# A change to a kernel

A Trainium2 kernel in Tile. Each change is traced through the code before it is run; then its result is given, and at the end why.

## The inputs

From the reference program:

~~~python
D_MODEL = 1024
BATCH = 1
SEQ = 1024
DEPTH = 1
DEC_BATCH = 8
DEC_SEQ = 16
PAST_LEN = 1024
CHUNK = 64
Q_BLOCK = 128
N_HEADS = 4
HEAD_DIM = 64
V_DIM = 2 * HEAD_DIM
ATTN_WIDTH = N_HEADS * V_DIM
CONV_WIDTH = D_MODEL - ATTN_WIDTH
MIX_WIDTH = ATTN_WIDTH + CONV_WIDTH
CONV_K = 31
QK_COLS = N_HEADS * 2 * HEAD_DIM
IN_COLS = 2 * QK_COLS + ATTN_WIDTH + 2 * CONV_WIDTH
D_FF = 4 * D_MODEL
N_MEM = 256
MEM_HEADS = 4
MEM_HEAD_DIM = 128
MEM_WIDTH = MEM_HEADS * MEM_HEAD_DIM
N_BUCKETS = 32
MAX_DISTANCE = 128
EPS = 1e-6
NEG_INF = -1e30
kernel_name = 'hybrid_diffattn_conformer_stream_step'
_drawn_inputs = setup_inputs
def setup_inputs(seed: int = 0) -> dict:
    key = jax.random.key(seed)
    ks = jax.random.split(key, 40)
    def nrm(k, shape, scale):
        return jax.random.normal(k, shape, jnp.float32) * scale
    def gain(k, shape):
        return 1.0 + 0.05 * jax.random.normal(k, shape, jnp.float32)
    return {
        'x_prompt': nrm(ks[0], (BATCH, SEQ, D_MODEL), 1.0),
        'x_sample': nrm(ks[1], (DEC_BATCH, DEC_SEQ, D_MODEL), 1.0),
        'cache_k': nrm(ks[2], (DEPTH, DEC_BATCH, PAST_LEN, N_HEADS, 2, HEAD_DIM), 1.0),
        'cache_v': nrm(ks[3], (DEPTH, DEC_BATCH, PAST_LEN, N_HEADS, V_DIM), 1.0),
        'cache_conv': nrm(ks[4], (DEPTH, DEC_BATCH, CONV_K - 1, CONV_WIDTH), 0.5),
        'cache_mem_k': nrm(ks[5], (DEPTH, DEC_BATCH, N_MEM, MEM_HEADS, MEM_HEAD_DIM), 1.0),
        'cache_mem_v': nrm(ks[6], (DEPTH, DEC_BATCH, N_MEM, MEM_HEADS, MEM_HEAD_DIM), 1.0),
        'mem_prompt': nrm(ks[7], (BATCH, N_MEM, D_MODEL), 1.0),
        'rel_table': nrm(ks[8], (N_BUCKETS, N_HEADS), 0.5),
        'g_mix': gain(ks[9], (DEPTH, D_MODEL)),
        'w_in': nrm(ks[10], (DEPTH, D_MODEL, IN_COLS), D_MODEL ** -0.5),
        'g_q': gain(ks[11], (DEPTH, HEAD_DIM)),
        'g_k': gain(ks[12], (DEPTH, HEAD_DIM)),
        'lam_vec': nrm(ks[13], (DEPTH, 4, HEAD_DIM), 0.1),
        'g_sub': gain(ks[14], (DEPTH, V_DIM)),
        'w_conv': nrm(ks[15], (DEPTH, CONV_K, CONV_WIDTH), CONV_K ** -0.5),
        'b_conv': nrm(ks[16], (DEPTH, CONV_WIDTH), 0.02),
        'ln_g': gain(ks[17], (DEPTH, CONV_WIDTH)),
        'ln_b': nrm(ks[18], (DEPTH, CONV_WIDTH), 0.02),
        'w_out': nrm(ks[19], (DEPTH, MIX_WIDTH, D_MODEL), MIX_WIDTH ** -0.5),
        'g_cross': gain(ks[20], (DEPTH, D_MODEL)),
        'g_mem': gain(ks[21], (DEPTH, D_MODEL)),
        'w_mq': nrm(ks[22], (DEPTH, D_MODEL, MEM_WIDTH), D_MODEL ** -0.5),
        'w_mk': nrm(ks[23], (DEPTH, D_MODEL, MEM_WIDTH), D_MODEL ** -0.5),
        'w_mv': nrm(ks[24], (DEPTH, D_MODEL, MEM_WIDTH), D_MODEL ** -0.5),
        'g_mq': gain(ks[25], (DEPTH, MEM_HEAD_DIM)),
        'g_mk': gain(ks[26], (DEPTH, MEM_HEAD_DIM)),
        'w_mo': nrm(ks[27], (DEPTH, MEM_WIDTH, D_MODEL), MEM_WIDTH ** -0.5),
        'g_ffn': gain(ks[28], (DEPTH, D_MODEL)),
        'w_ff1': nrm(ks[29], (DEPTH, D_MODEL, D_FF), D_MODEL ** -0.5),
        'w_ff2': nrm(ks[30], (DEPTH, D_FF, D_MODEL), D_FF ** -0.5),
    }
def setup_inputs(seed=0):
    import zlib
    import numpy as np
    out = dict(_drawn_inputs(seed))
    spreads = {}
    factors = {'lam_vec': 7.027, 'b_conv': 3.875, 'ln_b': 7.834, 'g_cross': 8.0, 'g_mq': 8.0}
    for name, (base, spread) in spreads.items():
        noise = np.random.default_rng([zlib.crc32(name.encode()), seed]).standard_normal(out[name].shape)
        drawn = base * np.exp(spread * noise) if base else spread * noise
        out[name] = __import__('jax').numpy.asarray(drawn.astype(out[name].dtype))
    for name, factor in factors.items():
        out[name] = (out[name] * factor).astype(out[name].dtype)
    return out
~~~

## The kernel

This version passes the check below. Parts that the changes do not touch are left out, as marked.

~~~python
# ... lines 1 to 5 stand in the diff
from concourse.masks import make_identity
from concourse._compat import with_exitstack
F32 = mybir.dt.float32
R32 = mybir.dt.float32r
AF = mybir.ActivationFunctionType
ALU = mybir.AluOpType
AX = mybir.AxisListType
PSUM = bass.MemoryType.PSUM
DRAM = bass.MemoryType.DRAM
P = 128
D = 1024
KT = D // P
NT = 9
NH = 4
EPS = 1e-6
# ... lines 21 to 23 left out
    (-255, -91, 15), (-90, -64, 14), (-63, -46, 13), (-45, -32, 12), (-31, -23, 11),
    (-22, -16, 10), (-15, -12, 9), (-11, -8, 8), (-7, -7, 7), (-6, -6, 6), (-5, -5, 5),
    (-4, -4, 4), (-3, -3, 3), (-2, -2, 2), (-1, -1, 1), (0, 0, 0), (1, 1, 17), (2, 2, 18),
    (3, 3, 19), (4, 4, 20), (5, 5, 21), (6, 6, 22), (7, 7, 23), (8, 11, 24), (12, 15, 25),
    (16, 22, 26), (23, 31, 27), (32, 45, 28), (46, 63, 29), (64, 90, 30), (91, 127, 31),
# ... lines 29 to 36 stand in the diff
def kernel_body(
    ctx: ExitStack, tc: tile.TileContext,
    x_prompt, x_sample, cache_k, cache_v, cache_conv, cache_mem_k, cache_mem_v, mem_prompt,
    rel_table, g_mix, w_in, g_q, g_k, lam_vec, g_sub, w_conv, b_conv, ln_g, ln_b, w_out,
    g_cross, g_mem, w_mq, w_mk, w_mv, g_mq, g_mk, w_mo, g_ffn, w_ff1, w_ff2,
    y_prompt, y_sample, k_prompt, v_prompt, conv_prompt, mem_k_prompt, mem_v_prompt,
    k_sample, v_sample, conv_sample,
):
    nc = tc.nc
    act, dve, pool, pe, sp = nc.scalar, nc.vector, nc.gpsimd, nc.tensor, nc.sync
    xf = [x_prompt[0, t * P:(t + 1) * P, :] for t in range(8)]
    xf.append(x_sample.rearrange("b t d -> (b t) d"))
    yf = [y_prompt[0, t * P:(t + 1) * P, :] for t in range(8)]
    yf.append(y_sample.rearrange("b t d -> (b t) d"))
    kf = [k_prompt[0, 0, t * P:(t + 1) * P].rearrange("t h m d -> t h (m d)") for t in range(8)]
    kf.append(k_sample[0].rearrange("b t h m d -> (b t) h (m d)"))
    vf = [v_prompt[0, 0, t * P:(t + 1) * P] for t in range(8)]
    vf.append(v_sample[0].rearrange("b t h e -> (b t) h e"))
    cst = ctx.enter_context(tc.tile_pool(name="cst", bufs=1))
    dram = ctx.enter_context(tc.tile_pool(name="dram", bufs=1, space=DRAM))
    wpool = ctx.enter_context(tc.tile_pool(name="wpool", bufs=WB))
    rpool = ctx.enter_context(tc.tile_pool(name="rpool", bufs=RB))
    small = ctx.enter_context(tc.tile_pool(name="small", bufs=4))
    def sm(w, tag, bufs=None):
# ... lines 61 to 68 stand in the diff
        raw = rpool.tile([P, 512], F32, name=name + "r", tag="r")
        for dst, src in dst_srcs:
            sp.dma_start(dst(raw), src)
        act.copy(u[:, 0, :n], raw[:, :n])
        nsplit[0] += 1
# ... lines 74 to 81 stand in the diff
        pe.matmul(out, ll, rh, start=False, stop=last)
    def split(dst_h, dst_l, ps, scale=None):
        if scale is None:
            act.copy(dst_h, ps)
            dve.tensor_sub(dst_l, ps, f32(dst_h))
        else:
            act.activation(dst_h, ps, AF.Copy, scale=scale)
            dve.scalar_tensor_tensor(out=dst_l, in0=ps, scalar=scale, in1=f32(dst_h),
# ... lines 90 to 95 stand in the diff
    ident = cst.tile([P, P], F32, name="ident")
    make_identity(nc, ident)
    neghalf = cst.tile([P, 8], F32, name="neghalf")
# ... lines 99 to 112 stand in the diff
    def load_x(t):
        xt = wk.tile([P, D], F32, name=f"x_{t}", tag="big", bufs=3)
        sp.dma_start(xt, xf[t])
        return xt
    xs = [load_x(t) for t in range(3)]
    NROW = 48
    NC_ = {}
    rows = wk.tile([P, 512], F32, name="rows", tag="zn", bufs=4)[:NROW, :P]
    r0 = 0
    for nm, src, n in (("g_mix", g_mix, 8), ("g_cross", g_cross, 8), ("g_mem", g_mem, 8),
                       ("g_ffn", g_ffn, 8), ("b_conv", b_conv, 4), ("ln_g", ln_g, 4),
                       ("ln_b", ln_b, 4), ("g_sub", g_sub, 1), ("g_mq", g_mq, 1)):
        sp.dma_start(rows[r0:r0 + n, :], src[0].rearrange("(k p) -> k p", p=P))
        NC_[nm] = r0
        r0 += n
    for nm, src in (("g_q", g_q), ("g_k", g_k)):
        NC_[nm] = r0
        for j in range(2):
            sp.dma_start(rows[r0:r0 + 1, j * 64:(j + 1) * 64], src)
        r0 += 1
    cols = cst.tile([P, NROW], F32, name="cols")
# ... lines 134 to 136 left out
    def col(nm, k=0):
        j = NC_[nm] + k
        return cols[:, j:j + 1]
    hT = [[None, None] for _ in range(3)]
    def norm_transpose(g):
        for j in range(3):
            t = 3 * g + j
            xt = xs[t]
            scr = rpool.tile([P, 512], F32, name=f"xs_{t}", tag="r")
            ms2 = sm(2, "msx2")
            for q in range(2):
                act.activation(scr, xt[:, q * 512:(q + 1) * 512], AF.Square, scale=1.0 / 32, accum_out=ms2[:, q:q + 1])
            ms = sm(1, "ms")
            pool.tensor_scalar(ms, ms2[:, 0:1], ms2[:, 1:2], EPS, op0=ALU.add, op1=ALU.add)
            rs = sm(1, "rs")
            rpow(rs, ms, 1)
            dve.tensor_scalar_mul(xt, xt, rs)
        for half in range(2):
            hT[g][half] = hp_.tile([P, 2, 4, 384], R32, name=f"h{g}_{half}", tag="hT")
            for kk in range(4):
                k = half * 4 + kk
                ps = bank("xT")
                for j in range(3):
                    pe.transpose(ps[:, j * P:(j + 1) * P], xs[3 * g + j][:, k * P:(k + 1) * P], ident)
# ... lines 161 to 228 stand in the diff
    for c in range(4):
# ... lines 230 to 236 stand in the diff
    dve.tensor_scalar_mul(gq, col("g_q"), -0.125)
    gqk = cst.tile([P, 1], F32, name="gqk")
    dve.tensor_mul(gqk, gq, col("g_k"))
    gmkb = cst.tile([P, P], F32, name="gmkb")
    sp.dma_start(gmkb, g_mk[0].partition_broadcast(P))
    lamb = wk.tile([P, 512], F32, name="lamb", tag="zn", bufs=4)[:, :256].rearrange("p (a d) -> p a d", a=4)
    sp.dma_start(lamb.rearrange("p a d -> p (a d)"),
                 lam_vec[0].rearrange("a d -> (a d)").partition_broadcast(P))
    lamp = wk.tile([P, 512], F32, name="lamp", tag="zn", bufs=4)[:, :128].rearrange("p (a d) -> p a d", a=2)
    dve.tensor_mul(lamp, lamb[:, 0::2, :], lamb[:, 1::2, :])
# ... lines 247 to 252 stand in the diff
    tabT = wk.tile([P, 512], F32, name="tabT", tag="zn", bufs=4)[:NH, :32]
    sp.dma_start(tabT, rel_table.rearrange("b h -> h b"))
    diag = wk.tile([P, 512], F32, name="diag", tag="zn", bufs=4)[:NH, :NDIAG]
    for lo, hi, b in BUCKETS:
        pool.tensor_copy(diag[:, lo + 255:hi + 256],
                         tabT[:, b:b + 1].broadcast_to([NH, hi - lo + 1]))
    dve.tensor_scalar(diag, diag, tabT[:, FAR:FAR + 1], -1.0, op0=ALU.subtract, op1=ALU.mult)
    ddiag = dram.tile([NH, NDIAG], F32, name="ddiag")
    sp.dma_start(ddiag, diag)
    brev = wk.tile([P, NH, 256], F32, name="brev", tag="big", bufs=3)
# ... lines 263 to 265 left out
    flip = wk.tile([P, 512], F32, name="flip", tag="zn", bufs=4)[:, :P]
# ... lines 267 to 269 left out
    bias = wk.tile([P, NH, 256], F32, name="bias", tag="big", bufs=3)
    dbias = dram.tile([16, NH, 256], F32, name="dbias")
# ... lines 272 to 282 left out
    selo = cst.tile([P, NH, 16], F32, name="selo")
# ... lines 284 to 295 left out
    mrow = wk.tile([P, 512], F32, name="mrow", tag="zn", bufs=4)[:, :64].rearrange("p (h q) -> p h q", h=NH)
    pool.memset(mrow, 0.0)
    pool.affine_select(out=mrow, in_=mrow, pattern=[[-32, NH], [-1, 16]], compare_op=ALU.not_equal, fill=1.0,
                       base=0, channel_multiplier=1)
    m0 = sm(1, "m0", 1)
# ... lines 301 to 378 stand in the diff
                dve.bn_aggr(out=mv, in_=st)
                ve = sm(1, "ve")
                pool.tensor_scalar_add(ve, mv[:, 1:2], EPS)
                rs = sm(1, "vrs")
                rpow(rs, ve, 1)
                x_ = wl.tile([P, 512], F32, name=f"xn{t}", tag="xn", bufs=3)
                dve.tensor_scalar(x_, ps, mv[:, 0:1], rs, op0=ALU.subtract, op1=ALU.mult)
                xn.append(x_)
                yield
            for ct in range(4):
                ps = bk("kT", f"cvT{g}_{ct}")
# ... lines 390 to 397 stand in the diff
                yield
    biasm, kSs, vss, qrs = {}, {}, {}, {}
    def load_bias(h):
        b = wk.tile([P, 512], F32, name=f"biasm{h}", tag="biasm", bufs=1)
        pool.memset(b[:, 0:256], 0.0)
        sp.dma_start(b[:, 256:512], dbm[:, h, :])
        biasm[h] = b
    def load_half(wi, h, c):
        r = wk.tile([P, 4, 2, 2, 64], F32, name=f"r{wi}_{h}_{c}", tag="rq", bufs=2)
        sp.dma_start(r.rearrange("p t m b d -> p t (m b d)"),
                     dq[wi][c * 512:(c + 1) * 512, h * 256:(h + 1) * 256].rearrange("(t p) c -> p t c", p=P))
        return r
    def prep_keys(h, kS, c):
        kr = load_half(1, h, c)
        for tp in range(2):
            ps = bk("tr", f"kst{h}_{c}_{tp}")
# ... lines 414 to 417 left out
            kk = slice(c * 512 + tp * 256, c * 512 + tp * 256 + 256)
# ... lines 419 to 423 left out
        vr = wk.tile([P, 4, P], F32, name=f"vr{h}_{c}", tag="rv", bufs=4)
# ... lines 425 to 427 left out
        ps = bk("tr", f"qst{h}_{pr}")
# ... lines 429 to 435 left out
    def attend(h, i, qs, kS, s0):
# ... lines 437 to 440 left out
        for m in range(2):
            pm = wk.tile([P, 1024], F32, name=f"p{h}_{i}_{m}", tag=f"p{m}", bufs=2 - m)
            mn = 3e38
            for lo, hi in ((0, c0), (c0, nk)):
# ... lines 445 to 451 left out
                add = biasm[h][:, 512 - n:512] if hi == nk else zero.broadcast_to([P, n])
# ... lines 453 to 459 left out
        cc = sm(1, "cc")
# ... lines 461 to 473 left out
    def pair_values(h, pr, wT, vs, s0):
# ... lines 475 to 487 left out
        ms = sm(2, "ms2")
# ... lines 489 to 519 left out
    def prompt_rest(h, i, st):
        pr = i // 2
        if i % 2 == 0:
            st["wT"] = [wk.tile([P, 2, 4, P], F32, name=f"wT{h}_{pr}_{jb}", tag="wT", bufs=4) for jb in range((2 * pr + 1) // 4 + 1)]
# ... lines 524 to 526 left out
    def alternate(a, b):
        live = [a, b]
        while live:
            for it in list(live):
                try:
                    next(it)
                except StopIteration:
                    live.remove(it)
                    continue
                yield
    def prompt_stream():
        st = {}
        prev = None
        for h in range(NH):
            for i in range(8):
                new = prompt_tile(h, i, st)
                if prev is None:
                    yield from new
                else:
                    yield from alternate(new, prev)
                prev = prompt_rest(h, i, st)
        yield from prev
    sx = {}
    def sample_setup():
# ... lines 551 to 562 left out
        for dst, wi, gain in ((q8, 0, gq), (k8, 1, col("g_k"))):
# ... lines 564 to 570 left out
            act.activation(dst.rearrange("p h q -> p (h q)"), ps, AF.Copy, scale=gain)
        r = rpool.tile([P, NH, P], F32, name="n8_2", tag="r")
        sp.dma_start(r.rearrange("p h e -> p (h e)"), dv[8 * P:9 * P, :])
        act.copy(v8[:, 0], r)
        pool.tensor_sub(v8[:, 1], r, f32(v8[:, 0]))
        bd = []
        for j in range(2):
            z = ws.tile([P, 640], F32, name=f"bd{j}", bufs=1)
            pool.memset(z, 0.0)
            bd.append(z)
        sx.update(biass=biass, biasn=biasn, q8=q8, k8=k8, v8=v8, bd=bd)
    def sample_keys(b):
        q8, z = sx["q8"], sx["bd"][b % 2]
        for m in range(2):
            mr = slice(m * 64, m * 64 + 64)
            pool.tensor_copy(z[mr].rearrange("p (h c) -> p h c", c=160)[:, :, m * 16:m * 16 + 16],
                             q8[mr, :, b * 16:(b + 1) * 16])
        zh = [z[:, h * P:(h + 1) * P] for h in range(NH)]
# ... lines 589 to 602 stand in the diff
            init, mn[0] = mn[0], sm(1, "smn", bufs=8)
            add = biass if c else zero.broadcast_to([P, 512])
            dve.tensor_tensor_reduce(out=pm[:, c * 512:(c + 1) * 512], in0=sb, in1=add, scale=1.0, scalar=init,
                                     op0=ALU.add, op1=ALU.min, accum_out=mn[0])
        sx["z", b] = zh
        sx["sc", b] = (pm, mn[0])
    def sample_weights(b):
        biasn, k8 = sx["biasn"], sx["k8"]
        zh = sx["z", b]
        pm, m1 = sx["sc", b]
        sb = bk("acc", f"ss{b}_2")
# ... lines 614 to 617 left out
        dve.tensor_tensor_reduce(out=pm[:, 1024:1152], in0=sb[:, :P], in1=biasn[:, wb:wb + P], scale=1.0,
                                 scalar=m1, op0=ALU.add, op1=ALU.min, accum_out=mn)
        s = sm(1, "ssum")
        act.activation(pm, pm, AF.Exp, bias=mn, scale=-1.0, accum_out=s)
        yield
        r = sm(1, "sr1")
        dve.reciprocal(r, s)
        dve.tensor_mul(r, r, lamcol)
        cm = ws.tile([P, 64], F32, name=f"cm{b}", tag="cm")
        dve.tensor_scalar_mul(cm, selc, r)
        wt = ws.tile([P, 9, 2, 64], R32, name=f"wt{b}", tag="wt", bufs=1)
        for t0, n in ((0, 8), (8, 1)):
            ps = bk("acc", f"wt{b}_{n}")
            for t in range(n):
                pe.matmul(ps[:, t * 64:(t + 1) * 64], pm[:, (t0 + t) * P:(t0 + t + 1) * P], cm, start=True, stop=True)
            split(wt[:, t0:t0 + n, 0, :], wt[:, t0:t0 + n, 1, :], ps[:, :n * 64].rearrange("p (t q) -> p t q", q=64))
            yield
        sx["wt", b] = wt
    def sample_values(b):
        wt, v8 = sx["wt", b], sx["v8"]
        po = bk("acc", f"spo{b}")
# ... lines 639 to 645 stand in the diff
            pe.matmul(po, lw, vh, start=t == 0, stop=False)
            pe.matmul(po, lw, vl, start=False, stop=t == 8)
            if t < 8:
                yield
        raw = ws.tile([P, 512], F32, name=f"raw{b}", tag="half")
        act.copy(raw, po)
        ps = bk("acc", f"so{b}")
        for h in range(NH):
            pe.matmul(ps[:16, h * P:(h + 1) * P], selo[:, h, :], raw[:, h * P:(h + 1) * P], start=True, stop=True)
        o16 = ws.tile([P, 512], F32, name=f"o16_{b}", tag="half")[:16]
        act.copy(o16, ps[:16, :])
        sp.dma_start(mix[8 * P + b * 16:8 * P + (b + 1) * 16, :], o16)
        yield
    def sample_stream():
        sample_setup()
        yield
        yield from sample_keys(0)
        for b in range(8):
            yield from sample_weights(b)
            if b < 7:
                yield from alternate(sample_keys(b + 1), sample_values(b))
            else:
                yield from sample_values(b)
    dmk = dram.tile([256, 512], F32, name="dmk")
    dmv = dram.tile([256, 512], F32, name="dmv")
    def mhalf(name):
        return ws.tile([P, 512], F32, name=name, tag="half")
# ... lines 673 to 681 stand in the diff
                act.activation(mhalf(f"mems{t}_{q}"), xt[:, q * 512:(q + 1) * 512], AF.Square, scale=1.0 / 32,
                               accum_out=ms2[:, q:q + 1])
            ms = sm(1, "msm")
            pool.tensor_scalar(ms, ms2[:, 0:1], ms2[:, 1:2], EPS, op0=ALU.add, op1=ALU.add)
            rs = sm(1, "rsm")
# ... lines 687 to 693 stand in the diff
                pe.transpose(ps[:, t * P:(t + 1) * P], mm_[t][:, k * P:(k + 1) * P], ident)
            split(mh[:, k // 4, 0, k % 4, :], mh[:, k // 4, 1, k % 4, :], ps[:, :256], col("g_mem", k))
            yield
        for which, wsrc in (("k", w_mk), ("v", w_mv)):
            for n in range(2):
                wu = []
                for kk in range(4):
                    src = wsrc[0, kk * 256:(kk + 1) * 256, n * 256:(n + 1) * 256].rearrange("(j p) c -> p j c", j=2)
                    wu.append(load_w([(lambda u: u.rearrange("p (j c) -> p j c", j=2), src)], 512, f"wm{which}{n}_{kk}"))
                    yield
                ps = bk("sc", f"m{which}{n}")
                for t in range(2):
                    for k in range(KT):
                        a = mh[:, k // 4]
                        c = (k % 2) * 256
                        mm3(ps[:, t * 256:(t + 1) * 256], a[:, 0, k % 4, t * P:(t + 1) * P], a[:, 1, k % 4, t * P:(t + 1) * P],
                            wu[k // 2][:, 0, c:c + 256], wu[k // 2][:, 1, c:c + 256], k == 0, k == KT - 1)
                yield
                mo = mhalf(f"m{which}o{n}")
                if which == "k":
                    sq = mhalf(f"mksq{n}")
                    act.activation(sq, ps, AF.Square, scale=1.0 / math.sqrt(P))
                    ms = sm(4, "mms4")
# ... lines 717 to 721 left out
                    rs = sm(4, "mrs4")
                    rpow(rs, ms, 4)
                    for c in range(4):
                        dve.scalar_tensor_tensor(out=mo[:, c * P:(c + 1) * P], in0=ps[:, c * P:(c + 1) * P],
                                                 scalar=rs[:, c:c + 1], in1=gmkb, op0=ALU.mult, op1=ALU.mult)
                else:
                    for t in range(2):
                        act.activation(mo[:, t * 256:(t + 1) * 256], ps[:, t * 256:(t + 1) * 256], AF.Copy, scale=vm[t][1])
# ... lines 730 to 732 left out
                dst = dmk if which == "k" else dmv
                sp.dma_start(dst.rearrange("(t p) c -> p t c", p=P)[:, :, n * 256:(n + 1) * 256], mv_)
                yield
    def weave(*streams):
        live = [[it, n, a, z, 0] for it, n, a, z in streams]
        while live:
            e = min(live, key=lambda e: e[2] + (e[3] - e[2]) * e[4] / e[1])
            e[4] += 1
            try:
                next(e[0])
# ... lines 743 to 753 stand in the diff
    xpool = ctx.enter_context(tc.tile_pool(name="xpool", bufs=9, reuse_waits="tile"))
    pc = ExitStack()
    wk = pc.enter_context(tc.tile_pool(name="wkC", bufs=2, reuse_waits="tile"))
    pps = pc.enter_context(tc.tile_pool(name="ppsC", bufs=1, space=PSUM, reuse_waits="tile"))
    PB.update({"mm": 2, "tr": 2, "sc": 2, "kT": 1, "sx": 1})
    GO = (2, 0, 1)
    def new_group(nm, g, half):
        return (mt if half else hc).tile([P, 2, 4, 384], R32, name=f"{nm}{g}_{half}", tag="hT")
    mkT = wk.tile([P, 2, NH, 256], R32, name="mkT", bufs=1)
    mvs = wk.tile([P, 2, 512], F32, name="mvs", bufs=1)
    def half(name):
        return wk.tile([P, 512], F32, name=name, tag="half", bufs=4)
    def memory_operands():
        for t in range(2):
            mk = half(f"mk{t}")
            sp.dma_start(mk, dmk[t * P:(t + 1) * P, :])
            pt = bk("tr", f"mkt{t}")
# ... lines 771 to 783 left out
    def mixed_attention(g):
        om = []
        for t in range(3 * g, 3 * g + 3):
# ... lines 787 to 789 left out
            if t == 8:
                sq8 = half("sq8")
                act.activation(sq8, o_, AF.Square, scale=1.0 / math.sqrt(P))
                ms = sm(4, "ms4")
                dve.tensor_reduce(out=ms, in_=sq8.rearrange("p (h e) -> p h e", h=NH), axis=AX.X, op=ALU.add)
                pool.tensor_scalar_add(ms, ms, EPS)
                rs = sm(4, "rs4")
# ... lines 797 to 810 left out
        ps = bk("mm", f"pj{t}_{n}")
# ... lines 812 to 815 left out
        for hf in range(2):
# ... lines 817 to 843 left out
    for g in GO:
        for t in range(3 * g, 3 * g + 3):
            proj_add(mT, wo, KT, t, 1)
            ms2 = square_sum(t, half(f"x2s{t}"))
            ms = sm(1, "ms")
# ... lines 849 to 854 left out
    wq = [load_w_plain(w_mq[0, k * P:(k + 1) * P, :], 512, f"wq{k}") for k in range(KT)]
    QS = 128 ** -0.5
    def cross_q(g):
        sc_ = sm(12, "scl", bufs=3)
        raws = []
        for j in range(3):
# ... lines 861 to 864 left out
            sq = half(f"q2s{t}")
            act.activation(sq, ps, AF.Square, scale=1.0 / math.sqrt(P))
            ms = sm(4, "ms4")
            dve.tensor_reduce(out=ms, in_=sq.rearrange("p (h d) -> p h d", h=NH), axis=AX.X, op=ALU.add)
            pool.tensor_scalar(ms, ms, eps2[t], None, op0=ALU.add)
            rs = sm(4, "rs4")
# ... lines 871 to 886 left out
    def cross_scores(g, h, st):
        nj = 3 if g < 2 else 2
        pm = wk.tile([P, 3, 256], F32, name=f"cp{g}_{h}", tag="cp")
        s = sm(3, "cs3")
        for j0_ in range(0, nj, 2):
            j1 = min(j0_ + 2, nj)
            sc = bk("sc", f"cs{g}_{h}_{j0_}").rearrange("p (j k) -> p j k", j=2)
# ... lines 894 to 901 left out
            for j in range(j0_, j1):
                act.activation(pm[:, j, :], sc[:, j - j0_, :], AF.Exp, bias=nb[:, j - j0_:j - j0_ + 1],
                               scale=scl[g][:, 3 * h + j:3 * h + j + 1], accum_out=s[:, j:j + 1])
# ... lines 905 to 909 left out
        st[g, h] = pm
    def cross_values(g, h, st):
# ... lines 912 to 915 left out
        for kt in range(2):
# ... lines 917 to 919 left out
            pT.append(wpool.tile([P, 512], F32, name=f"cpT{g}_{h}_{kt}", tag="w"))
# ... lines 921 to 929 left out
    def cross_prompt_stream():
        st = {}
        prev = iter(())
        for g in GO:
            for h in range(NH):
                yield from alternate(cross_scores(g, h, st), prev)
                prev = cross_values(g, h, st)
        yield from prev
    cx = {}
    def mem_scores(b):
# ... lines 940 to 943 left out
        kr = wpool.tile([P, 2, 512], F32, name=f"mkr{b}", tag="w")
        sp.dma_start(kr, cache_mem_k[0, b].rearrange("(t p) h d -> p t (h d)", p=P))
        sc = bk("sx", f"msc{b}")
        for hp in range(2):
# ... lines 948 to 986 left out
        ps = bk("sx", f"mso{b}")
# ... lines 988 to 997 left out
        ps = bk("sx", "o2sT")
# ... lines 999 to 1008 left out
    for g in (0, 1, 2):
        for t in range(3 * g, 3 * g + 3):
# ... lines 1011 to 1013 left out
            ms = sm(1, "ms")
# ... lines 1015 to 1019 left out
    wk = ctx.enter_context(tc.tile_pool(name="wkF", bufs=2, reuse_waits="tile"))
    pin["p"] = ctx.enter_context(tc.tile_pool(name="ppsF", bufs=8, space=PSUM, reuse_waits="tile"))
    GS = [2] * 16
    j0 = 0
    for gi, G in enumerate(GS):
        hid = {}
        for j in range(j0, j0 + G):
            w1 = []
            for half in range(2):
                src = w_ff1[0, half * 512:(half + 1) * 512, j * P:(j + 1) * P].rearrange("(k p) c -> p k c", p=P)
# ... lines 1030 to 1065 left out
def kernel(**inputs):
# ... lines 1067 to 1073 left out
    for name in _INS:
        a = _np.ascontiguousarray(inputs[name])
        arrays[f"in_{name}_dram"] = a
        args.append(nc.dram_tensor(f"in_{name}_dram", a.shape, _mybir.dt.from_np(a.dtype), kind="ExternalInput").ap())
    for i, (shape, dtype) in enumerate(_OUTS):
        dt = _mybir.dt.from_np(_np.dtype(dtype))
        args.append(nc.dram_tensor(f"out_{i}_dram", shape, dt, kind="ExternalOutput").ap())
# ... lines 1081 to 1084 left out
~~~

## The check

Each version is built for the chip and then run in the instruction-level simulator with its race detector on. The run must end, and the outputs must be finite and agree with the reference within bounds. A version can fail by a data race, a semaphore race, a deadlock, NaN or inf, wrong values, a read of memory that it has not written, or a refusal by the build. The simulator fills memory that was never written with NaN and refuses most reads of bytes that still belong to an earlier tile. Tile gives a tile its slot at its first write; tiles of one tag take their slots in the order in which the code first writes them, while other ready work may be reordered; a deadlock over slots is found when the kernel is built.

## Change 1, to the kernel above

~~~diff
--- before.py
+++ after.py
@@ -1,5 +1,6 @@
 import math
 from contextlib import ExitStack
+from itertools import islice
 import concourse.bass as bass
 import concourse.tile as tile
 from concourse import mybir
@@ -29,8 +30,10 @@
 ]
 FAR = 15
 NDIAG = 383
-WB, RB = 9, 6
-WP, WL, WS, WM = (0, .95), (.05, .25), (.05, 1), (.6, 1)
+WB, RB, VB, KB = 8, 6, 3, 3
+NS1 = 100
+W1S, W1G = (0, 1), (0, 1)
+WP, WL, WS, WM = (0, .95), (.2, .8), (0, 1), (.4, .95)
 def f32(ap):
     return ap.bitcast(F32)
 @with_exitstack
@@ -61,8 +64,10 @@
         return small.tile([P, w], F32, name=tag, tag=tag, bufs=bufs)
     wx = []
     nsplit, every = [0], [3]
-    def load_w(dst_srcs, n, name):
-        if wx and nsplit[0] % 11 >= 9:
+    def load_w(dst_srcs, n, name, ring=None):
+        if ring:
+            u = ring[0].tile([P, 2, 512], R32, name=name, tag=ring[1], bufs=ring[2])
+        elif wx and nsplit[0] % 11 >= 9:
             u = wx[0].tile([P, 2, 512], R32, name=name, tag="wx")
         else:
             u = wpool.tile([P, 2, 512], R32, name=name, tag="w")
@@ -74,8 +79,8 @@
         eng = pool if nsplit[0] % every[0] else dve
         eng.tensor_sub(u[:, 1, :n], raw[:, :n], f32(u[:, 0, :n]))
         return u
-    def load_w_plain(src, n, name):
-        return load_w([(lambda u: u[:, :n], src)], n, name)
+    def load_w_plain(src, n, name, ring=None):
+        return load_w([(lambda u: u[:, :n], src)], n, name, ring)
     def mm3(out, lh, ll, rh, rl, first, last):
         pe.matmul(out, lh, rh, start=first, stop=False)
         pe.matmul(out, lh, rl, start=False, stop=False)
@@ -90,6 +95,10 @@
                                      op0=ALU.mult, op1=ALU.subtract)
     def rpow(out, ms, n):
         pool.tensor_tensor(out, ms, neghalf[:, :n], op=ALU.pow)
+    def gate(out, x, scale, bias):
+        act.activation(out, x, AF.Exp, scale=scale, bias=bias)
+        pool.tensor_scalar_add(out, out, 1.0)
+        dve.reciprocal(out, out)
     def tok(a, k, t, hl):
         g, c = divmod(t, 3)
         return a[g][k // 4][:, hl, k % 4, c * P:(c + 1) * P]
@@ -99,14 +108,12 @@
     pool.memset(neghalf, -0.5)
     zero = cst.tile([P, 1], F32, name="zero")
     pool.memset(zero, 0.0)
-    p1 = ExitStack()
-    hp_ = p1.enter_context(tc.tile_pool(name="hp", bufs=6, reuse_waits="tile"))
+    pg, p1 = ExitStack(), ExitStack()
+    hp_ = pg.enter_context(tc.tile_pool(name="hp", bufs=6, reuse_waits="tile"))
+    wg = pg.enter_context(tc.tile_pool(name="wkg", bufs=2, reuse_waits="tile"))
     wk = p1.enter_context(tc.tile_pool(name="wk1", bufs=2, reuse_waits="tile"))
     wx.append(p1.enter_context(tc.tile_pool(name="wx", bufs=2, reuse_waits="tile")))
     pps = p1.enter_context(tc.tile_pool(name="pps1", bufs=8, space=PSUM, reuse_waits="tile"))
-    pca, pcv = ExitStack(), ExitStack()
-    cva = pca.enter_context(tc.tile_pool(name="cva", bufs=1, side="right", reuse_waits="tile"))
-    cv = pcv.enter_context(tc.tile_pool(name="cv", bufs=4, side="right", reuse_waits="tile"))
     pin = {"p": pps}
     def bank(name):
         return pin["p"].tile([P, 512], F32, name=name, tag="ps")
@@ -161,68 +168,46 @@
                 split(hT[g][half][:, 0, kk, :], hT[g][half][:, 1, kk, :], ps[:, :384], col("g_mix", k))
         for t in range(3 * g + 3, min(3 * g + 6, NT)):
             xs.append(load_x(t))
-    def load_wz(ct):
-        wz = []
-        for kk in range(4):
-            dst = []
-            for j in range(2):
-                k = 2 * kk + j
-                src = w_in[0, k * P:(k + 1) * P, 1536:2560].rearrange("p (s c) -> p s c", s=2)[:, :, ct * P:(ct + 1) * P]
-                dst.append((lambda u, j=j: u[:, j * 256:(j + 1) * 256].rearrange("p (s c) -> p s c", s=2), src))
-            wz.append(load_w(dst, 512, f"wz{ct}_{kk}"))
-        return wz
-    acc = cva.tile([P, 4, 1152], F32, name="acc", tag="acc")
-    cpb, csb = [], []
-    for ct in range(4):
-        cp = cv.tile([P, 1054], F32, name=f"cp{ct}", tag="cp")
-        cs = cv.tile([P, 8, 46], F32, name=f"cs{ct}", tag="cs")
-        cpb.append(cp)
-        csb.append(cs)
-        pool.memset(cp[:, 0:30], 0.0)
-    def glu(ct, wz, g):
-        cp, cs = cpb[ct], csb[ct]
-        pab = [bank(f"zu{ct}_{g}_{s}") for s in range(2)]
-        for s in range(2):
-            for k in range(KT):
-                o = (k % 2) * 256 + s * P
-                mm3(pab[s][:, :384], wz[k // 2][:, 0, o:o + P], wz[k // 2][:, 1, o:o + P],
-                    hT[g][k // 4][:, 0, k % 4, :], hT[g][k // 4][:, 1, k % 4, :], k == 0, k == KT - 1)
-        sg = wk.tile([P, 384], F32, name=f"sg{ct}_{g}", tag="sg")
-        act.activation(sg, pab[1][:, :384], AF.Sigmoid)
-        n = 384 if g < 2 else 256
-        dve.tensor_mul(cp[:, 30 + g * 384:30 + g * 384 + n], pab[0][:, :n], sg[:, :n])
-        if g == 2:
-            dve.tensor_mul(cs[:, :, 30:46], pab[0][:, 256:384].rearrange("p (b t) -> p b t", t=16),
-                           sg[:, 256:384].rearrange("p (b t) -> p b t", t=16))
-    def history(ct):
-        hist = cv.tile([120, 2, P], F32, name=f"hist{ct}", tag="hist", bufs=1)
-        for j in range(2):
-            sp.dma_start(hist[:, j, :], cache_conv[0, 4 * j:4 * j + 4, :, ct * P:(ct + 1) * P].rearrange("b t c -> (b t) c"))
-        ps = bank(f"hi{ct}")
-        for j in range(2):
-            pe.transpose(ps[:, j * 120:(j + 1) * 120], hist[:, j, :], ident[:120, :120])
-        dve.tensor_copy(csb[ct][:, :, 0:30], ps[:, :240].rearrange("p (b t) -> p b t", t=30))
-    def conv_state(ct):
-        cp, cs = cpb[ct], csb[ct]
-        ps = bank(f"st{ct}")
-        pe.transpose(ps[:30, 0:P], cp[:, 1024:1054], ident)
-        for j in range(2):
-            cst_ = cv.tile([P, 4, 30], F32, name=f"cst{ct}_{j}", tag="cst", bufs=2)
-            pool.tensor_copy(cst_, cs[:, 4 * j:4 * j + 4, 16:46])
-            pe.transpose(ps[:120, (1 + j) * P:(2 + j) * P], cst_.rearrange("p b t -> p (b t)"), ident)
-        convp = cv.tile([30, P], F32, name=f"convp{ct}", tag="convp", bufs=1)
-        convs = cv.tile([120, 2, P], F32, name=f"convs{ct}", tag="convs", bufs=1)
-        act.copy(convp, ps[:30, 0:P])
-        act.copy(convs, ps[:120, P:3 * P].rearrange("p (j c) -> p j c", j=2))
-        sp.dma_start(conv_prompt[0, 0, :, ct * P:(ct + 1) * P], convp)
-        for j in range(2):
-            sp.dma_start(conv_sample[0, 4 * j:4 * j + 4, :, ct * P:(ct + 1) * P].rearrange("b t c -> (b t) c"), convs[:, j, :])
-    wz0 = None
+    gkb = cst.tile([P, 64], F32, name="gkb")
+    sp.dma_start(gkb, g_k[0].partition_broadcast(P))
+    dq = [dram.tile([NT * P, D], F32, name="dq0"), dram.tile([NT * P, D], F32, name="dq1")]
+    dv = dram.tile([NT * P, 512], F32, name="dv")
+    def project(wi, wu, t):
+        ps = bank(f"z{wi}_{t}")
+        for k in range(KT):
+            mm3(ps, tok(hT, k, t, 0), tok(hT, k, t, 1), wu[k][:, 0, :], wu[k][:, 1, :], k == 0, k == KT - 1)
+        zn = wk.tile([P, 512], F32, name=f"zn{wi}_{t}", tag="zn", bufs=4)
+        if wi == 2:
+            act.copy(zn, ps)
+            sp.dma_start(vf[t].rearrange("t h e -> t (h e)"), zn)
+            sp.dma_start(dv[t * P:(t + 1) * P, :], zn)
+            return
+        sq = wk.tile([P, 512], F32, name=f"sq{wi}_{t}", tag="sq")
+        act.activation(sq, ps, AF.Square, scale=0.125)
+        ms = sm(8, "ms8")
+        dve.tensor_reduce(out=ms, in_=sq.rearrange("p (a d) -> p a d", a=8), axis=AX.X, op=ALU.add)
+        pool.tensor_scalar_add(ms, ms, EPS)
+        rs = sm(8, "rs8")
+        rpow(rs, ms, 8)
+        dve.tensor_mul(zn.rearrange("p (a d) -> p a d", a=8), ps.rearrange("p (a d) -> p a d", a=8),
+                       rs.unsqueeze(2).broadcast_to([P, 8, 64]))
+        zd = wk.tile([P, 8, 2, 64], F32, name=f"zd{wi}_{t}", tag="big", bufs=3)
+        act.copy(zd, zn.rearrange("p (a d) -> p a d", a=8).unsqueeze(2).broadcast_to([P, 8, 2, 64]))
+        sp.dma_start(dq[wi][t * P:(t + 1) * P, :], zd.rearrange("p a b d -> p (a b d)"))
+        if wi == 1:
+            ko = wk.tile([P, 512], F32, name=f"ko{t}", tag="sq")
+            pool.tensor_mul(ko.rearrange("p (a d) -> p a d", a=8), zn.rearrange("p (a d) -> p a d", a=8),
+                            gkb.unsqueeze(1).broadcast_to([P, 8, 64]))
+            sp.dma_start(kf[t].rearrange("t h c -> t (h c)"), ko)
+    def load_qkv(wi):
+        return [load_w_plain(w_in[0, k * P:(k + 1) * P, wi * 512:(wi + 1) * 512], 512, f"wqkv{wi}_{k}") for k in range(KT)]
+    wq = None
     for g in range(3):
         norm_transpose(g)
         if g == 0:
-            wz0 = load_wz(0)
-        glu(0, wz0, g)
+            wq = load_qkv(0)
+        for t in range(3 * g, 3 * g + 3):
+            project(0, wq, t)
     wcrow = wk.tile([P, 512], F32, name="wcrow", tag="zn", bufs=4)[:31]
     sp.dma_start(wcrow, w_conv[0])
     ps0 = bank("ps0")
@@ -230,7 +215,6 @@
         pe.transpose(ps0[:, c * 32:c * 32 + 31], wcrow[:, c * P:(c + 1) * P], ident[:31, :31])
     wc = cst.tile([P, 4, 31], F32, name="wc")
     dve.tensor_copy(wc, ps0[:, :128].rearrange("p (c j) -> p c j", j=32)[:, :, :31])
-    history(0)
     gsub = cst.tile([P, 1], F32, name="gsub")
     dve.tensor_scalar_mul(gsub, col("g_sub"), 1.0 - LAM_INIT)
     gq = cst.tile([P, 1], F32, name="gq")
@@ -247,6 +231,8 @@
     lams = sm(2, "lams", 1)
     dve.tensor_reduce(out=lams, in_=lamp, axis=AX.X, op=ALU.add)
     act.activation(lams, lams, AF.Exp)
+    nln = cst.tile([P, 8], F32, name="nln")
+    dve.tensor_scalar_mul(nln, cols[:, NC_["ln_g"]:NC_["ln_g"] + 8], -1.0)
     neglam = cst.tile([P, 1], F32, name="neglam")
     dve.tensor_sub(neglam, lams[:, 1:2], lams[:, 0:1])
     dve.tensor_scalar_add(neglam, neglam, -LAM_INIT)
@@ -301,78 +287,119 @@
     dve.tensor_reduce(out=m0, in_=mrow, axis=AX.XY, op=ALU.add)
     dve.tensor_scalar(lamcol, m0, -1.0, -1.0, op0=ALU.add, op1=ALU.mult)
     dve.scalar_tensor_tensor(out=lamcol, in0=lamcol, scalar=neglam, in1=m0, op0=ALU.mult, op1=ALU.add)
-    for ct in range(1, 4):
-        wz = load_wz(ct)
-        history(ct)
-        for g in range(3):
-            glu(ct, wz, g)
-            if g == 0:
-                conv_state(ct - 1)
-    conv_state(3)
-    gkb = cst.tile([P, 64], F32, name="gkb")
-    sp.dma_start(gkb, g_k[0].partition_broadcast(P))
-    dq = [dram.tile([NT * P, D], F32, name="dq0"), dram.tile([NT * P, D], F32, name="dq1")]
-    dv = dram.tile([NT * P, 512], F32, name="dv")
-    for wi in range(3):
-        wu = [load_w_plain(w_in[0, k * P:(k + 1) * P, wi * 512:(wi + 1) * 512], 512, f"wqkv{wi}_{k}") for k in range(KT)]
+    for wi in (1, 2):
+        wu = load_qkv(wi)
         for t in range(NT):
-            ps = bank(f"z{wi}_{t}")
-            for k in range(KT):
-                mm3(ps, tok(hT, k, t, 0), tok(hT, k, t, 1), wu[k][:, 0, :], wu[k][:, 1, :], k == 0, k == KT - 1)
-            zn = wk.tile([P, 512], F32, name=f"zn{wi}_{t}", tag="zn", bufs=4)
-            if wi == 2:
-                act.copy(zn, ps)
-                sp.dma_start(vf[t].rearrange("t h e -> t (h e)"), zn)
-                sp.dma_start(dv[t * P:(t + 1) * P, :], zn)
-                continue
-            sq = wk.tile([P, 512], F32, name=f"sq{wi}_{t}", tag="sq")
-            act.activation(sq, ps, AF.Square, scale=0.125)
-            ms = sm(8, "ms8")
-            dve.tensor_reduce(out=ms, in_=sq.rearrange("p (a d) -> p a d", a=8), axis=AX.X, op=ALU.add)
-            pool.tensor_scalar_add(ms, ms, EPS)
-            rs = sm(8, "rs8")
-            rpow(rs, ms, 8)
-            dve.tensor_mul(zn.rearrange("p (a d) -> p a d", a=8), ps.rearrange("p (a d) -> p a d", a=8),
-                           rs.unsqueeze(2).broadcast_to([P, 8, 64]))
-            zd = wk.tile([P, 8, 2, 64], F32, name=f"zd{wi}_{t}", tag="big", bufs=3)
-            act.copy(zd, zn.rearrange("p (a d) -> p a d", a=8).unsqueeze(2).broadcast_to([P, 8, 2, 64]))
-            sp.dma_start(dq[wi][t * P:(t + 1) * P, :], zd.rearrange("p a b d -> p (a b d)"))
-            if wi == 1:
-                ko = wk.tile([P, 512], F32, name=f"ko{t}", tag="sq")
-                pool.tensor_mul(ko.rearrange("p (a d) -> p a d", a=8), zn.rearrange("p (a d) -> p a d", a=8),
-                                gkb.unsqueeze(1).broadcast_to([P, 8, 64]))
-                sp.dma_start(kf[t].rearrange("t h c -> t (h c)"), ko)
-    for pair in ((0, 1), (2, 3)):
-        for j in range(31):
-            for c in pair:
-                ap_, as_ = acc[:, c, 0:1024], acc[:, c, 1024:1152].rearrange("p (b t) -> p b t", t=16)
-                wj = wc[:, c, j:j + 1]
-                if j == 0:
-                    dve.tensor_scalar(ap_, cpb[c][:, 0:1024], wj, col("b_conv", c), op0=ALU.mult, op1=ALU.add)
-                    dve.tensor_scalar(as_, csb[c][:, :, 0:16], wj, col("b_conv", c), op0=ALU.mult, op1=ALU.add)
-                else:
-                    dve.scalar_tensor_tensor(out=ap_, in0=cpb[c][:, j:j + 1024], scalar=wj, in1=ap_,
-                                             op0=ALU.mult, op1=ALU.add)
-                    dve.scalar_tensor_tensor(out=as_, in0=csb[c][:, :, j:j + 16], scalar=wj, in1=as_,
-                                              op0=ALU.mult, op1=ALU.add)
+            project(wi, wu, t)
     p1.close()
     wx.clear()
-    pcv.close()
     p2 = ExitStack()
     pps = p2.enter_context(tc.tile_pool(name="pps2", bufs=1, space=PSUM, reuse_waits="tile"))
-    wk = p2.enter_context(tc.tile_pool(name="wkA", bufs=2, reuse_waits="tile"))
+    ws = p2.enter_context(tc.tile_pool(name="wkS", bufs=2, side="right", reuse_waits="tile"))
+    pcv = ExitStack()
+    cv = pcv.enter_context(tc.tile_pool(name="cv", bufs=2, side="right", reuse_waits="tile"))
     mix = dram.tile([NT * P, 512], F32, name="mix")
     dcv = dram.tile([3, P, 4, 384], F32, name="dcv")
+    dacc = dram.tile([4, P, 1152], F32, name="dacc")
     PB = {"sc": 2, "tr": 1, "kT": 2, "ss": 2, "acc": 1}
     def bk(tag, name):
         return pps.tile([P, 512], F32, name=name, tag=tag, bufs=PB[tag])
+    def load_wz(ct):
+        wz = []
+        for kk in range(4):
+            dst = []
+            for j in range(2):
+                k = 2 * kk + j
+                src = w_in[0, k * P:(k + 1) * P, 1536:2560].rearrange("p (s c) -> p s c", s=2)[:, :, ct * P:(ct + 1) * P]
+                dst.append((lambda u, j=j: u[:, j * 256:(j + 1) * 256].rearrange("p (s c) -> p s c", s=2), src))
+            wz.append(load_w(dst, 512, f"wz{ct}_{kk}"))
+        return wz
+    def history(ct, cs):
+        hist = cv.tile([120, 2, P], F32, name=f"hist{ct}", tag="hist", bufs=1)
+        for j in range(2):
+            sp.dma_start(hist[:, j, :], cache_conv[0, 4 * j:4 * j + 4, :, ct * P:(ct + 1) * P].rearrange("b t c -> (b t) c"))
+        ps = bk("tr", f"hi{ct}")
+        for j in range(2):
+            pe.transpose(ps[:, j * 120:(j + 1) * 120], hist[:, j, :], ident[:120, :120])
+        dve.tensor_copy(cs[:, :, 0:30], ps[:, :240].rearrange("p (b t) -> p b t", t=30))
+    def conv_state(ct, cp, cs):
+        ps = bk("tr", f"st{ct}")
+        pe.transpose(ps[:30, 0:P], cp[:, 1024:1054], ident)
+        for j in range(2):
+            cst_ = cv.tile([P, 4, 30], F32, name=f"cst{ct}_{j}", tag="cst", bufs=2)
+            pool.tensor_copy(cst_, cs[:, 4 * j:4 * j + 4, 16:46])
+            pe.transpose(ps[:120, (1 + j) * P:(2 + j) * P], cst_.rearrange("p b t -> p (b t)"), ident)
+        convp = cv.tile([30, P], F32, name=f"convp{ct}", tag="convp", bufs=1)
+        convs = cv.tile([120, 2, P], F32, name=f"convs{ct}", tag="convs", bufs=1)
+        act.copy(convp, ps[:30, 0:P])
+        act.copy(convs, ps[:120, P:3 * P].rearrange("p (j c) -> p j c", j=2))
+        sp.dma_start(conv_prompt[0, 0, :, ct * P:(ct + 1) * P], convp)
+        for j in range(2):
+            sp.dma_start(conv_sample[0, 4 * j:4 * j + 4, :, ct * P:(ct + 1) * P].rearrange("b t c -> (b t) c"), convs[:, j, :])
+    def gated(ct, g, cp, cs, wz):
+        pab = {}
+        for s in (1, 0):
+            pab[s] = bk("sc", f"zu{ct}_{g}_{s}")
+            for k in range(KT):
+                o = (k % 2) * 256 + s * P
+                mm3(pab[s][:, :384], wz[k // 2][:, 0, o:o + P], wz[k // 2][:, 1, o:o + P],
+                    hT[g][k // 4][:, 0, k % 4, :], hT[g][k // 4][:, 1, k % 4, :], k == 0, k == KT - 1)
+                if k % 4 == 3:
+                    yield
+            if s:
+                sg = wg.tile([P, 384], F32, name=f"sg{ct}_{g}", tag="sg", bufs=1)
+                gate(sg, pab[1][:, :384], -1.0, 0.0)
+        n = 384 if g < 2 else 256
+        dve.tensor_mul(cp[:, 30 + g * 384:30 + g * 384 + n], pab[0][:, :n], sg[:, :n])
+        if g == 2:
+            dve.tensor_mul(cs[:, :, 30:46], pab[0][:, 256:384].rearrange("p (b t) -> p b t", t=16),
+                           sg[:, 256:384].rearrange("p (b t) -> p b t", t=16))
+        yield
+    def conv_taps(ct, cp, cs):
+        acc = cv.tile([P, 1152], F32, name=f"acc{ct}", tag="acc", bufs=1)
+        ap_, as_ = acc[:, 0:1024], acc[:, 1024:1152]
+        av = as_.rearrange("p (b t) -> p b t", t=16)
+        for j in range(31):
+            wj = wc[:, ct, j:j + 1]
+            if j == 0:
+                dve.tensor_scalar(ap_, cp[:, 0:1024], wj, col("b_conv", ct), op0=ALU.mult, op1=ALU.add)
+                pool.tensor_scalar(av, cs[:, :, 0:16], wj, col("b_conv", ct), op0=ALU.mult, op1=ALU.add)
+            else:
+                dve.scalar_tensor_tensor(out=ap_, in0=cp[:, j:j + 1024], scalar=wj, in1=ap_, op0=ALU.mult, op1=ALU.add)
+                tp = cv.tile([P, 8, 16], F32, name=f"tp{ct}_{j}", tag="tp", bufs=2)
+                pool.tensor_scalar(tp, cs[:, :, j:j + 16], wj, None, op0=ALU.mult)
+                pool.tensor_add(av, tp, av)
+            if j % 2:
+                yield
+        sp.dma_start(dacc[ct], acc)
+        yield
+    def conv_stream():
+        wz, taps, prev = load_wz(0), iter(()), None
+        for ct in range(4):
+            cp = cv.tile([P, 1054], F32, name=f"cp{ct}", tag="cp")
+            cs = cv.tile([P, 8, 46], F32, name=f"cs{ct}", tag="cs")
+            pool.memset(cp[:, 0:30], 0.0)
+            history(ct, cs)
+            for g in range(3):
+                yield from alternate(gated(ct, g, cp, cs, wz), islice(taps, 5))
+                if g == 0 and prev:
+                    conv_state(ct - 1, *prev)
+            if ct < 3:
+                wz = load_wz(ct + 1)
+            yield from taps
+            prev = (cp, cs)
+            taps = conv_taps(ct, cp, cs)
+        conv_state(3, *prev)
+        yield from taps
     def conv_norm():
         for g in range(3):
             xn = []
             for t in range(3 * g, 3 * g + 3):
                 ps = bk("ss", f"cvt{t}")
+                al = wl.tile([P, 4, P], F32, name=f"al{t}", tag="al", bufs=1)
+                sp.dma_start(al, dacc[:, :, t * P:(t + 1) * P].rearrange("c p t -> p c t"))
                 for ct in range(4):
-                    pe.transpose(ps[:, ct * P:(ct + 1) * P], acc[:, ct, t * P:(t + 1) * P], ident)
+                    pe.transpose(ps[:, ct * P:(ct + 1) * P], al[:, ct, :], ident)
                 st = sm(6, "bst")
                 dve.bn_stats(out=st, in_=ps)
                 mv = sm(2, "bmv")
@@ -390,8 +417,8 @@
                 for j in range(3):
                     pe.transpose(ps[:, j * P:(j + 1) * P], xn[j][:, ct * P:(ct + 1) * P], ident)
                 sg = wl.tile([P, 384], F32, name=f"sl{g}_{ct}", tag="sl", bufs=1)
-                act.activation(sg, ps[:, :384], AF.Sigmoid, scale=col("ln_g", ct), bias=col("ln_b", ct))
-                zt = wl.tile([P, 384], F32, name=f"zt{g}_{ct}", tag="zt", bufs=2)
+                gate(sg, ps[:, :384], nln[:, ct:ct + 1], nln[:, 4 + ct:5 + ct])
+                zt = wl.tile([P, 384], F32, name=f"zt{g}_{ct}", tag="zt", bufs=1)
                 dve.tensor_scalar(zt, ps[:, :384], col("ln_g", ct), col("ln_b", ct), op0=ALU.mult, op1=ALU.add)
                 pool.tensor_mul(zt, zt, sg)
                 sp.dma_start(dcv[g, :, ct], zt)
@@ -589,14 +616,16 @@
         pm = ws.tile([P, 1152], F32, name=f"sp{b}", tag="sp", bufs=2)
         biass, mn = sx["biass"], [3e38]
         for c in range(2):
-            kr = ws.tile([P, 4, 512], F32, name=f"kr{b}_{c}", tag="kr")
-            sp.dma_start(kr, cache_k[0, b, c * 512:(c + 1) * 512].rearrange("(t p) h m d -> p t (h m d)", p=P))
+            kr = []
+            for cc in range(2):
+                kr.append(ws.tile([P, 2, 512], F32, name=f"kr{b}_{c}_{cc}", tag="kr", bufs=KB))
+                sp.dma_start(kr[cc], cache_k[0, b, c * 512 + cc * 256:c * 512 + cc * 256 + 256].rearrange("(t p) h m d -> p t (h m d)", p=P))
             sb = bk("ss", f"ss{b}_{c}")
             for h in range(NH):
                 ps = bk("kT", f"kT{b}_{c}_{h}")
                 for t in range(4):
-                    pe.transpose(ps[:, t * P:(t + 1) * P], kr[:, t, h * P:(h + 1) * P], ident)
-                u = ws.tile([P, 512], F32, name=f"ku{b}_{c}_{h}", tag="ku", bufs=3)
+                    pe.transpose(ps[:, t * P:(t + 1) * P], kr[t // 2][:, t % 2, h * P:(h + 1) * P], ident)
+                u = ws.tile([P, 512], F32, name=f"ku{b}_{c}_{h}", tag="ku", bufs=2)
                 (act.copy if h % 2 else dve.tensor_copy)(u, ps)
                 pe.matmul(sb, zh[h], u, start=h == 0, stop=h == NH - 1)
                 yield
@@ -639,7 +668,7 @@
         for t in range(9):
             lw = wt[:, t].rearrange("p l q -> p (l q)")
             if t < 8:
-                u = load_w_plain(cache_v[0, b, t * P:(t + 1) * P].rearrange("p h e -> p (h e)"), 512, f"vu{b}_{t}")
+                u = load_w_plain(cache_v[0, b, t * P:(t + 1) * P].rearrange("p h e -> p (h e)"), 512, f"vu{b}_{t}", (ws, "vu", VB))
                 vh, vl = u[:, 0, :], u[:, 1, :]
             else:
                 vh, vl = (v8[:, hl].rearrange("p h e -> p (h e)") for hl in range(2))
@@ -673,9 +702,8 @@
     def memory_stream():
         mm_ = []
         vm = []
-        mem2 = ws.tile([P, 2, D], F32, name="mem2", tag="kr")
         for t in range(2):
-            xt = mem2[:, t, :]
+            xt = ws.tile([P, D], F32, name=f"mem{t}", tag="kr", bufs=KB)
             sp.dma_start(xt, mem_prompt[0, t * P:(t + 1) * P, :])
             ms2 = sm(2, "msm2")
             for q in range(2):
@@ -687,7 +715,7 @@
             rpow(rs, ms, 1)
             vm.append((ms, rs))
             mm_.append(xt)
-        mh = cva.tile([P, 2, 2, 4, 256], R32, name="mem", tag="acc")
+        mh = wl.tile([P, 2, 2, 4, 256], R32, name="mem", bufs=1)
         for k in range(KT):
             ps = bk("kT", f"memT{k}")
             for t in range(2):
@@ -743,11 +771,14 @@
             except StopIteration:
                 live.remove(e)
     every[0] = 1000
+    samples = sample_stream()
+    weave((islice(samples, NS1), NS1, *W1S), (conv_stream(), 122, *W1G))
+    pcv.close()
+    pg.close()
+    wk = p2.enter_context(tc.tile_pool(name="wkA", bufs=2, reuse_waits="tile"))
     wl = p2.enter_context(tc.tile_pool(name="wkL", bufs=2, side="right", reuse_waits="tile"))
-    ws = p2.enter_context(tc.tile_pool(name="wkS", bufs=2, side="right", reuse_waits="tile"))
-    weave((prompt_stream(), 176, *WP), (conv_norm(), 21, *WL), (sample_stream(), 161, *WS), (memory_stream(), 32, *WM))
+    weave((prompt_stream(), 176, *WP), (conv_norm(), 21, *WL), (samples, 161 - NS1, *WS), (memory_stream(), 32, *WM))
     p2.close()
-    pca.close()
     every[0] = 2
     mt = ctx.enter_context(tc.tile_pool(name="mt", bufs=3, reuse_waits="tile"))
     hc = ctx.enter_context(tc.tile_pool(name="hc", bufs=3, reuse_waits="tile"))
~~~

### Trace

1. The hunks in order:
 - Import of `islice`.
 - Constants `WB` 9→8, `VB, KB = 3, 3`, `NS1 = 100`, new weave spans.
 - `load_w` gains `ring`.
 - New `gate` (Exp, +1, reciprocal).
 - Pools: `hp` and new `wkg` on `pg`; `cva` goes.
 - Projections move to phase 1 as `project`.
 - `nln` added.
 - GLU and conv become generators on pool `cv`, spilling `acc` to DRAM `dacc`.
 - `conv_norm` reads `al` back.
 - `kr` becomes two [P,2,512] tiles per chunk on three slots; `ku` 3→2.
 - `cache_v` uses ring `vu`.
 - `memory_stream` takes two [P,1024] `kr` tiles, and `mh` from `wl`.
 - Two weaves, with the sample stream cut by `islice`.

2. Weights in phase 1. `load_qkv(0)` has nsplit 0..7, all tag "w", 8 slots for 8 tiles. wi=1 has nsplit 8..15, of which 9 and 10 go to "wx". wi=2 has 16..23, with 20 and 21 on "wx". Each set frees after its last `project`, and the next set's loads wait on that only. `wx.clear()` precedes the later loads. This closes.

3. Is `gate` the sigmoid? It gives 1/(1+exp(-x)) with scale -1. For the norm, `nln` negates 8 columns from `ln_g`: the row list puts `ln_g` (4) and `ln_b` (4) next to each other, so `nln[:, 4 + ct]` is -ln_b. Input is PSUM on ScalarE; the Pool step touches only SBUF. Values near |x|≈6 cannot overflow exp. Correct.

4. Conv generator. `cp` is written 0:30 by memset, then 30..414, 414..798, 798..1054; `cs` 0:30 by `history`, 30:46 at g=2. Taps read to column 31+1023 and `cs` to 46: in bounds and written. `cp` has 2 slots. Taps of ct-1 yield 16 times: 5 per group through `islice`, the rest by `yield from taps`. So they and `conv_state(ct-1)` are emitted before cp(ct+1) is first written. `acc` (1 slot) is stored to `dacc[ct]` before the next `acc`. The "sc" banks are used only by `gated` there, and pab[1] frees after `gate`. The stream has 15+90+3+16 = 124 yields against the constant 122, which alters only pacing.

5. `dacc` back: `dacc[:, :, t * P:(t + 1) * P]` as "c p t -> p c t" fills `al` [P,4,128]; t=8 covers 1024:1152, the sample part. Tile tracks the DRAM tile. Pool closing: `cv` is above `wkS` on the right and closed before `wkL`; `pg` is closed on the left before `wkA`. Closed. Whether `sample_setup` takes a tile from `wk` lies in left-out lines.

6. The `kr` ring has three slots, and `memory_stream` now holds two of them as separate tiles until its last transpose at k=7. Can its two tiles and the key chunks block each other? The position of each stream in the second weave decides. Sample yields: setup 1, keys 8, weights 3, values 9 (8 plus the final). Total 1+8+8·3+7·8+8·9 = 161, equal to the constant. So steps: b occupies 10+20b to 29+20b. For b=5, weights take 110–112, and the alternation starts with keys(6) at 113, 115, ..., 127 and values at 114, ..., 128, 129. Keys step 121 opens c=1, 125 is c=1 h=2, 127 is c=1 h=3.

7. Weave 2 starts at sample step 101 with priority e4/61; memory has 0.4 + 0.55·m/32. Sample e4=24 (step 125) is at .3934, then memory m=0 at .4000, sample e4=25 (step 126, values) at .4098, memory m=1 at .4172, sample e4=26 (step 127) at .4262. There is no yield in the load loop, so m=0 emits both `mem0` and `mem1` and `memT0`; m=1 emits `memT1`.
 Code order is therefore: keys(6) c1 h2; mem0, mem1, memT0; values; memT1; keys(6) c1 h3.

8. "kr" slots by hand. keys(6) c=0 takes two, c1_0 the third, c1_1 one freed by c=0. mem0 takes the other c=0 slot. mem1 then needs the slot of c1_0 or c1_1. Both are read by every h: `kr[t // 2][:, t % 2, h * P:(h + 1) * P]` for t 0..3. The last reader is h3, emitted later at step 127. So mem1's DMA waits on the h3 transposes.

9. "kT" banks by hand: `PB` gives "kT" 2. First writes go in code order: h2, memT0, memT1, h3. memT0's t=0 transpose reads only mem0, so it takes a bank; its t=1 transpose reads `mm_[1]`, which is mem1, and the `split` that frees the bank needs both. memT1 takes the second bank once h2's is copied out, and is stuck the same way. h3 then has no bank.
 The cycle: h3 waits for a bank of memT0 or memT1; these wait for mem1; mem1 waits for a `kr` slot; that slot waits for h3.

10. Could something else break it? Reordering cannot let h3 ahead of memT1, as one tag's first writes keep code order. `conv_norm` at .4 and .4286 is in its t steps of g=1 (tag "ss"), not its "kT" steps. Any unseen "kT" user would only add holders. Before the change one tile `mem2` took one `kr` slot whole: memT0's first write then waited for all of it, so a half-supplied bank could not arise. This cycle does not depend on timing.

11. Remaining places. `vu` with 3 slots: each u is consumed by its two matmuls before later ones are needed. `ku` with 2 likewise. `mh` on `wl` is written per k and fully before the mm3 reads. `islice(samples, NS1)` stops without consuming step 101.

12. Weighing: arithmetic, addressing and pool order hold. The slot cycle over "kr" and "kT" is fixed by code order and should be found when the kernel is built. The forecast is a deadlock.

Verdict before the run: it deadlocks (chance of passing: 5 in 100).

### Result

The version deadlocked.

~~~text
DeadlockException: Deadlock detected!
Tile vr2_0_5247 (needed by I-5248, InstDMACopy from kernel.py::452) is waiting for a slot of tag 'rv' of pool 'wkA' (bufs=4); all of that tag's slots are held by vr0_0_3953, vr0_1_4161, vr1_0_4527, vr1_1_4828.
Tile biasm2_5172 (needed by I-5173, InstMemset from kernel.py::429) is waiting for a slot of tag 'biasm' of pool 'wkA' (bufs=1); all of that tag's slots are held by biasm1_4460.
Tile mem1_5018 (needed by I-5019, InstDMACopy from kernel.py::707) is waiting for a slot of tag 'kr' of pool 'wkS' (bufs=3); all of that tag's slots are held by kr6_1_0_4776, kr6_1_1_4778, mem0_5007.
Tile po0_3_4537 (needed by I-4538, InstMatmult from kernel.py::507) is waiting for a slot of tag 'acc' of pool 'pps2' (bufs=1); all of that tag's slots are held by spo5_4473.
Tile vu6_3_5840 (needed by I-5843, InstTensorCopy from kernel.py::77) is waiting for a slot of tag 'vu' of pool 'wkS' (bufs=3); all of that tag's slots are held by vu6_0_5467, vu6_1_5569, vu6_2_5733.
Tile wmv0_0_6227 (needed by I-6230, InstTensorCopy from kernel.py::77) is waiting for a slot of tag 'w' of pool 'wpool' (bufs=8); all of that tag's slots are held by wmk0_0_5454, wmk0_1_5505, wmk0_2_5557, wmk0_3_5610, wmk1_0_5847, wmk1_1_5905, wmk1_2_5974, wmk1_3_6028.
Tile vu6_7r_6283 (needed by I-6284, InstDMACopy from kernel.py::76) is waiting for a slot of tag 'r' of pool 'rpool' (bufs=6); all of that tag's slots are held by vu6_3r_5841, vu6_4r_5956, vu6_5r_6047, vu6_6r_6196, wmv0_0r_6228, wmv0_1r_6265.
Tile r0_2_0_5245 (needed by I-5246, InstDMACopy from kernel.py::434) is waiting for a slot of tag 'rq' of pool 'wkA' (bufs=2); all of that tag's slots are held by r0_1_1_4826, r1_2_0_5176.
Tile kT6_1_3_5092 (needed by I-5093, InstMatmult from kernel.py::627) is waiting for a slot of tag 'kT' of pool 'pps2' (bufs=2); all of that tag's slots are held by memT0_5030, memT1_5063.
[cut]
~~~

## Trying a fix

Steps 8 and 9 found it. The message's `mem1_5018` line shows `kr` held by `kr6_1_0`, `kr6_1_1` and `mem0`; its `kT6_1_3` line shows `kT` held by `memT0` and `memT1`. The memory tiles need slots outside `kr`; tag `w` offers equal 4 KiB slots.

~~~diff
--- before.py
+++ after.py
@@ -704,5 +704,5 @@
         vm = []
         for t in range(2):
-            xt = ws.tile([P, D], F32, name=f"mem{t}", tag="kr", bufs=KB)
+            xt = wpool.tile([P, D], F32, name=f"mem{t}", tag="w")
             sp.dma_start(xt, mem_prompt[0, t * P:(t + 1) * P, :])
             ms2 = sm(2, "msm2")
~~~

`mem1` no longer waits for a key chunk, so both `kT` banks can drain. No space is added: `[P, D]` fills one `w` slot exactly. Two of eight slots stay taken until `memT7`; `wmk0` fits beside them, and `wmk1` comes after that last reader. In the message only memory weights hold `w`. The risk is a second cycle, over `acc`, `r` or `vu`. Chance of passing: 77 in 100.

The patched version passed the check.

The run confirms that taking the memory tiles out of `kr` ends the deadlock and that no second cycle was hidden; the patched version was not run on a chip. The patch cures the fault for the check. It gives up two `w` slots until `memT7`, so part of `wmk1` may wait for them. A larger `KB` is another place to mend, if the space allows; no run tried it.

## Why change 1 failed

The case rests on a rule in the check's text: a tile gets its slot at its first write, and one tag's first writes keep code order. A slot cycle that follows from that order cannot be reordered away. Before change 1 one "kr" slot covered both halves of `mem2`, so no bank could wait for the second half's slot after the first half had its own.

On a chip. The build stops while the instructions are being ordered, so no program exists and nothing reaches a chip.

The trace in hindsight. Steps 7 to 9 decided it. Recounted: 161 sample yields, steps 121, 125 and 127, priorities .3934, .4000, .4098, .4172 and .4262, and 124 conv yields all hold.

Step 10 says more than the code shows with "memT0's first write then waited for all of it": that transpose reads only the t=0 half of `mem2`. Step 6's "10+20b to 29+20b" fits b up to 6 only: the last b has no keys to alternate with and takes steps 150 to 161. Step 2's "wait on that only" leaves out the `r` slot that `load_w` takes for each raw tile. Step 1 is wrong that the projections "move to phase 1": they already ran there, before `p1.close()`, and only the one for `wi` 0 moves, into the `norm_transpose` loop. Step 5 left the tiles of `sample_setup` open, and the patched version passed without touching them. The trace named no second fault, and the run showed none.

To carry over. When one tile is split into two of the same tag, look for a loop that fills one bank from both. Check whether the second tile's slot is held by a tile whose last reader needs a bank of the tag that the loop fills, later in code order, and whether the loop's tiles ahead of that reader take all the banks of the tag.
